# A change to a kernel

A Trainium2 kernel in Tile. Each change is traced through the code before it is run; then its result is given, and at the end why.

## The inputs

From the reference program:

~~~python
D_MODEL = 1024
BATCH = 1
SEQ = 1024
DEPTH = 1
N_META = 16
BLOCK = 128
META_PAD = BLOCK - N_META
RET_HEADS = 4
RET_DK = D_MODEL // 8
RET_DV = D_MODEL // 4
DIFF_HEADS = 8
DIFF_HD = D_MODEL // 16
DIFF_VD = 2 * DIFF_HD
CONV_WIDTH = D_MODEL
CONV_K = 3
N_BRANCH = 3
BRANCH_W = D_MODEL
D_FF = 4 * D_MODEL
EPS = 1e-6
NEG_INF = -1e30
IN_WIDTHS = (RET_HEADS * RET_DK, RET_HEADS * RET_DK, RET_HEADS * RET_DV, RET_HEADS * RET_DV,
             2 * DIFF_HEADS * DIFF_HD, 2 * DIFF_HEADS * DIFF_HD, DIFF_HEADS * DIFF_VD,
             CONV_WIDTH, CONV_WIDTH, CONV_WIDTH, N_BRANCH * D_MODEL)
D_IN = sum(IN_WIDTHS)
kernel_name = "hybrid_retention_diffattn_shortconv_block"
_drawn_inputs = setup_inputs
def setup_inputs(seed: int = 0) -> dict:
    key = jax.random.key(seed)
    ks = jax.random.split(key, 13)
    nrm = jax.random.normal
    f32 = jnp.float32
    return {
        "x": nrm(ks[0], (BATCH, SEQ, D_MODEL), f32),
        "meta_tokens": nrm(ks[1], (N_META, D_MODEL), f32),
        "norm1_w": 1.0 + 0.02 * nrm(ks[2], (DEPTH, D_MODEL), f32),
        "w_in": nrm(ks[3], (DEPTH, D_MODEL, D_IN), f32) * D_MODEL ** -0.5,
        "conv_w": nrm(ks[4], (DEPTH, CONV_K, CONV_WIDTH), f32) * CONV_K ** -0.5,
        "diff_lambda": 0.1 * nrm(ks[5], (DEPTH, 4, DIFF_HD), f32),
        "diff_subln_w": 1.0 + 0.02 * nrm(ks[6], (DEPTH, DIFF_VD), f32),
        "w_branch": nrm(ks[7], (DEPTH, N_BRANCH, BRANCH_W, D_MODEL), f32) * BRANCH_W ** -0.5,
        "w_out": nrm(ks[8], (DEPTH, D_MODEL, D_MODEL), f32) * D_MODEL ** -0.5,
        "norm2_w": 1.0 + 0.02 * nrm(ks[9], (DEPTH, D_MODEL), f32),
        "w_up": nrm(ks[10], (DEPTH, D_MODEL, D_FF), f32) * D_MODEL ** -0.5,
        "w_down": nrm(ks[11], (DEPTH, D_FF, D_MODEL), f32) * D_FF ** -0.5,
        "final_norm_w": 1.0 + 0.02 * nrm(ks[12], (D_MODEL,), f32),
    }
def setup_inputs(seed=0):
    import zlib
    import numpy as np
    out = dict(_drawn_inputs(seed))
    spreads = {}
    factors = {'diff_subln_w': 7.148, 'norm2_w': 3.545, 'final_norm_w': 2.875}
    for name, (base, spread) in spreads.items():
        noise = np.random.default_rng([zlib.crc32(name.encode()), seed]).standard_normal(out[name].shape)
        drawn = base * np.exp(spread * noise) if base else spread * noise
        out[name] = __import__('jax').numpy.asarray(drawn.astype(out[name].dtype))
    for name, factor in factors.items():
        out[name] = (out[name] * factor).astype(out[name].dtype)
    return out
~~~

## The kernel

This version passes the check below. Parts that the changes do not touch are left out, as marked.

~~~python
import math
from contextlib import ExitStack, nullcontext
import numpy as np
import concourse.bacc as bacc
import concourse.bass as bass
import concourse.tile as tile
from concourse import mybir
from concourse._compat import with_exitstack
from concourse.bass_utils import run_bass_kernel_spmd
F32 = mybir.dt.float32
F32R = mybir.dt.float32r
I32 = mybir.dt.int32
AF = mybir.ActivationFunctionType
ALU = mybir.AluOpType
P = 128
D = 1024
SEQ = 1024
META = 16
T = SEQ + META
KT = D // P
FF = 4 * D
EPS = 1e-6
NEG = -1e30
LAM_INIT = 0.8 - 0.6 * math.exp(-0.3 * 0)
RH = 4
DH = 8
G_RQ, G_RK, G_RV, G_RG = 0, 4, 8, 16
G_DQ, G_DK, G_DV = 24, 32, 40
G_CB, G_CC, G_CX, G_GATE = 48, 56, 64, 72
CH_ALL = ((0, 348), (348, 346), (694, 346))
CH_TOK = ((META, 512), (META + 512, 512))
CH_CONV = ((META - 2, 342), (META + 340, 342), (META + 682, 342))
V_N1, V_N2, V_FN, V_CONV, V_SUB = 0, 8, 16, 24, 48
R_GK, R_KD, R_KM, R_S, R_S2 = 0, 4, 8, 12, 16
C_Z, C_ID, C_MASK, C_RT = 0, T, T + P, T + 2 * P
C_W = T + 2 * P + 20
SLOTS = {"H": 16, "A": 6, "Q": 4, "B": 4, "S": 2, "C": 8, "t2": 7, "R": 1}
PSB = {"mm": 3, "s": 2, "t": 2, "o": 1}
TCK = dict(schedule_with_timeline_sim=True)
TURNS = ("mm", "s", "t", "mm", "s", "t", "mm")
LOE = (0, 1)
SQP = (2,)
SQL = 0
VL = 2
HP = 0
LAG = 1
POOLF = ((1, 2, 3, 5, 6, 7), (1, 3, 5, 7), (1, 5))
TAIL = ((0, 512), (512, 256), (768, 256))
ATT_WAITS = (0, 0, 1, 1, 1, 2, 2, 2, 1, 1, 2, 2)
RET_WAITS = (2, 1, 2, 1, 2, 1, 2, 1, 2)
def split_cols(n):
    k = max(1, -(-n // 512))
    out, c = [], 0
    for i in range(k):
        w = -(-(n - c) // (k - i))
        w += w % 2
        w = min(w, n - c)
        out.append((c, w))
        c += w
    return out
@with_exitstack
def trunk_kernel(ctx: ExitStack, tc, x, w_in, w_branch, w_out, w_up, w_down, w_down2, w_down3, vecs, lam_in, consts, y):
    nc = tc.nc
    PSUM = bass.MemoryType.PSUM
    mixers, gates = ExitStack(), ExitStack()
    cp = ctx.enter_context(tc.tile_pool(name="cp", bufs=1, side="left"))
    sm = mixers.enter_context(tc.tile_pool(name="sm", bufs=6, side="left"))
    ap = mixers.enter_context(tc.tile_pool(name="ap", bufs=1, side="left"))
    sp = mixers.enter_context(tc.tile_pool(name="sp", bufs=1, side="left"))
    xp = gates.enter_context(tc.tile_pool(name="xp", bufs=1, side="right"))
    wp = gates.enter_context(tc.tile_pool(name="wp", bufs=3, side="right"))
    ps = gates.enter_context(tc.tile_pool(name="ps", bufs=1, space=PSUM))
    dp = ctx.enter_context(tc.tile_pool(name="dp", bufs=1, space=bass.MemoryType.DRAM))
    uid = [0]
    def slot(tag, shape, dt=F32):
        uid[0] += 1
        return (xp if tag in ("H", "R", "t2") else sp).tile(shape, dt, tag=tag, bufs=SLOTS[tag], name=f"{tag}{uid[0]}")
    def bank(tag):
        uid[0] += 1
        return ps.tile([P, 512], F32, tag=tag, bufs=PSB[tag], name=f"p{tag}{uid[0]}")
    def small(shape, tag, dt=F32, bufs=4):
        uid[0] += 1
        return sm.tile(shape, dt, tag=tag, bufs=bufs, name=f"{tag}{uid[0]}")
    def dram(shape):
        uid[0] += 1
        return dp.tile(shape, F32, tag=f"d{uid[0]}", name=f"d{uid[0]}")
    v = nc.vector
    a = nc.scalar
    def f32(ap):
        return ap.bitcast(F32)
    cst = ap.tile([P, C_W], F32, name="cst")
    vec = cp.tile([P, 49], F32, name="vec")
    onesr = cp.tile([P, P], F32R, name="onesr")
    epst = cp.tile([P, 1], F32, name="epst")
    wsub = cp.tile([P, 1], F32, name="wsub")
    nlam = cp.tile([P, 1], F32, name="nlam")
    ma = [ap.tile([96, 256], F32R, name=f"ma{i}") for i in range(1)]
    vm = [ap.tile([96, P], F32R, name=f"vm{i}") for i in range(2)]
    ident = cst[:, C_ID:C_ID + P]
    mask = cst[:, C_MASK:C_MASK + P]
    zb = cst[:, C_Z:C_Z + T]
    def rt(col, h, n=P):
        return cst[0:n, C_RT + col + h:C_RT + col + h + 1]
    with tc.high_priority():
        a.preload_act_table_set("natural_log_exp_and_others")
    v.memset(epst, EPS)
    ones = f32(onesr)
    v.memset(ones, 1.0)
    for t in ma + vm:
        v.memset(f32(t), 0.0)
    def split(src, hi, lo, eng=None):
        a.copy(out=hi, in_=src)
        (eng or v).tensor_tensor(out=lo, in0=src, in1=f32(hi), op=ALU.subtract)
    HW = D // 2
    def weights(src, tag=None, lo_eng=nc.gpsimd):
        out = []
        with tc.high_priority():
            for z in range(2):
                uid[0] += 1
                raw = wp.tile([P, HW], F32, tag="raw", name=f"raw{uid[0]}")
                nc.sync.dma_start(out=raw, in_=src[:, z * HW:(z + 1) * HW])
                if tag is None:
                    hi = wp.tile([P, HW], F32R, tag="whi", name=f"whi{uid[0]}")
                    lo = wp.tile([P, HW], F32R, tag="wlo", name=f"wlo{uid[0]}")
                else:
                    both = slot(tag, [P, 2, HW], F32R)
                    hi, lo = both[:, 0], both[:, 1]
                split(raw, hi, lo, lo_eng)
                out.append((hi, lo))
        return out
    def kstep(pt, wt, xs, i, c0, w, start, stop):
        hi, lo = wt[i // 4]
        s = slice((i % 4) * P, (i % 4 + 1) * P)
        xh, xl = xs[i]
        nc.tensor.matmul(pt, lhsT=hi[:, s], rhs=xh[:, c0:c0 + w], start=start, stop=False)
        nc.tensor.matmul(pt, lhsT=hi[:, s], rhs=xl[:, c0:c0 + w], start=False, stop=False)
        nc.tensor.matmul(pt, lhsT=lo[:, s], rhs=xh[:, c0:c0 + w], start=False, stop=stop)
    turns = ["mm"]
    spin = [0]
    def next_bank():
        spin[0] += 1
        return bank(turns[spin[0] % len(turns)])
    def gemm(wt, xs, c0, w):
        pt = next_bank()[:, 0:w]
        n = len(xs)
        for i in range(n):
            kstep(pt, wt, xs, i, c0, w, i == 0, i == n - 1)
        return pt
    def gemm2(wt, xs):
        pts = [next_bank() for _ in range(2)]
        n = len(xs)
        for i in range(n):
            for j in range(2):
                kstep(pts[j], wt, xs, i, j * 512, 512, i == 0, i == n - 1)
        return pts
    def rstd_from(ssq, n, r, u):
        a.activation(out=r, in_=ssq, func=AF.Ln, scale=1.0 / n, bias=epst)
        a.activation(out=r, in_=r, func=AF.Exp, scale=-0.5)
        v.scalar_tensor_tensor(out=u, in0=ssq, scalar=n * EPS, in1=r, op0=ALU.add, op1=ALU.mult)
        v.scalar_tensor_tensor(out=u, in0=u, scalar=-0.5 / n, in1=r, op0=ALU.mult, op1=ALU.mult)
        v.scalar_tensor_tensor(out=r, in0=u, scalar=1.5, in1=r, op0=ALU.add, op1=ALU.mult)
        return r
    def split_scaled(src, scale, hi, lo):
        a.activation(out=hi, in_=src, func=AF.Copy, scale=scale)
        v.scalar_tensor_tensor(out=lo, in0=src, scalar=scale, in1=f32(hi), op0=ALU.mult, op1=ALU.subtract)
    xr = [slot("C", [P, T]) for _ in range(KT)]
    def load_x(ks):
        with tc.high_priority():
            for k in ks:
                nc.sync.dma_start(out=xr[k], in_=x[:, k, :])
    H = [(slot("H", [P, T], F32R), slot("H", [P, T], F32R)) for _ in range(KT)]
    R = slot("R", [P, T])
    def first_groups(g0, g1):
        load_x(range(0, 1))
        with tc.high_priority():
            nc.sync.dma_start(out=vec, in_=vecs)
        wts = [weights(w_in[g0], lo_eng=nc.vector if LOE[0] else nc.gpsimd)]
        load_x(range(1, 3))
# ... lines 179 to 181 left out
        def step(j, i):
            for (c0, w), pt in zip(CH_ALL, pts[j]):
                kstep(pt[:, 0:w], wts[j], H, i, c0, w, i == 0, i == KT - 1)
        def squares(k):
            a.activation(out=xr[k], in_=xr[k], func=AF.Square)
            if 0 < k < KT - 1:
                (nc.gpsimd if k in SQP else v).tensor_tensor(out=xr[0], in0=xr[0], in1=xr[k], op=ALU.add)
# ... lines 189 to 195 left out
        for k in range(KT - SQL, KT):
            squares(k)
        for (c0, w), tag in zip(CH_ALL, ("o", "t", "o")):
            c = slice(c0, c0 + w)
            ssq = bank(tag)[:, 0:w]
            v.tensor_tensor(out=xr[0][:, c], in0=xr[0][:, c], in1=xr[KT - 1][:, c], op=ALU.add)
            nc.tensor.matmul(ssq, lhsT=ones, rhs=xr[0][:, c], start=True, stop=True)
            with tc.high_priority() if HP > 1 else nullcontext():
                rstd_from(ssq, D, R[:, c], slot("t2", [P, w]))
        for k in range(KT - VL, KT):
            step(1, k)
        return [[pt[:, 0:w] for (c0, w), pt in zip(CH_ALL, pp)] for pp in pts]
    def scaled(out, pt, c0, w):
        v.tensor_tensor(out=out, in0=pt, in1=R[:, c0:c0 + w], op=ALU.mult)
    def lambdas():
        lamt = slot("t2", [P, 320])
        nc.sync.dma_start(out=lamt[:, 0:256], in_=lam_in)
        lp = lamt[:, 256:320]
        ls = small([P, 4], "ls", bufs=1)
        for i in range(2):
            v.tensor_tensor(out=lp, in0=lamt[:, i * 128:i * 128 + 64], in1=lamt[:, i * 128 + 64:i * 128 + 128], op=ALU.mult)
            v.tensor_reduce(out=ls[:, i:i + 1], in_=lp, axis=mybir.AxisListType.X, op=ALU.add)
        a.activation(out=ls[:, 2:4], in_=ls[:, 0:2], func=AF.Exp)
        v.tensor_tensor(out=nlam, in0=ls[:, 3:4], in1=ls[:, 2:3], op=ALU.subtract)
        v.tensor_scalar(out=nlam, in0=nlam, scalar1=-LAM_INIT, scalar2=None, op0=ALU.add)
        v.tensor_scalar(out=wsub, in0=vec[:, V_SUB:V_SUB + 1], scalar1=1.0 - LAM_INIT, scalar2=None, op0=ALU.mult)
    dT, cT, rT = (dram([P, KT, SEQ]) for _ in range(3))
    def meta_stack(dst, src, first, scale=None):
        n = src.shape[-1]
        hi_rows = (0, 64) if first else (0, 32)
# ... lines 226 to 236 left out
    def transpose_pairs(src, ncol, each):
        for half in range(2):
            tp = bank("t")
            for i in range(4):
                c0 = META + (half * 4 + i) * P
                nc.tensor.transpose(tp[:, i * P:(i + 1) * P], src[:, c0:c0 + P], ident)
            each(half, tp)
# ... lines 244 to 292 left out
    def diff_attn(h, ops):
# ... lines 294 to 297 left out
        def logits(b, m, st):
# ... lines 299 to 323 left out
            return pt
        def combine(p0, p1, st):
            rs = small([P, 2], "rs")
            v.reciprocal(out=rs, in_=st)
            v.tensor_scalar(out=p1, in0=p1, scalar1=rs[:, 1:2], scalar2=nlam, op0=ALU.mult, op1=ALU.mult)
            v.scalar_tensor_tensor(out=p0, in0=p0, scalar=rs[:, 0:1], in1=p1, op0=ALU.mult, op1=ALU.add)
# ... lines 330 to 360 left out
        def subnorm(g):
            oc = o32[:, g * 256:(g + 1) * 256]
            wk = slot("t2", [P, 2, 256])
            sq = slot("t2", [P, 2, 256], F32R)
            a.activation(out=wk[:, 0], in_=oc, func=AF.Square)
            split(wk[:, 0], sq[:, 0], sq[:, 1])
            ssq = bank("t")[:, 0:256]
            nc.tensor.matmul(ssq, lhsT=onesr, rhs=sq[:, 0], start=True, stop=False)
            nc.tensor.matmul(ssq, lhsT=onesr, rhs=sq[:, 1], start=False, stop=True)
            r = rstd_from(ssq, P, wk[:, 0], wk[:, 1])
            v.scalar_tensor_tensor(out=oc, in0=oc, scalar=wsub, in1=r, op0=ALU.mult, op1=ALU.mult)
# ... lines 372 to 443 left out
            def put_v(i, tp):
                split(tp.rearrange("p (c v) -> p c v", v=P), vt[i][0][:, :, z * P:(z + 1) * P], vt[i][1][:, :, z * P:(z + 1) * P])
# ... lines 446 to 474 left out
    def mm3(out, l, r, start, stop):
        nc.tensor.matmul(out, lhsT=l[0], rhs=r[0], start=start, stop=False)
        nc.tensor.matmul(out, lhsT=l[0], rhs=r[1], start=False, stop=False)
        nc.tensor.matmul(out, lhsT=l[1], rhs=r[0], start=False, stop=stop)
    def ret_core(h, ops, yt):
# ... lines 480 to 484 left out
        def put_k(i, tp):
            c = slice(i * 512, i * 512 + 512)
            a.activation(out=kth[:, c], in_=tp, func=AF.Copy, scale=rt(R_KD, h))
            v.scalar_tensor_tensor(out=ktl[:, c], in0=tp, scalar=rt(R_KD, h), in1=f32(kth[:, c]),
                                   op0=ALU.mult, op1=ALU.subtract)
# ... lines 490 to 496 left out
        for half in range(2):
# ... lines 498 to 516 left out
        def turn(c, ysb):
            tp = bank("t")
            for z in range(2):
                for j in range(2):
                    nc.tensor.transpose(tp[:, (2 * z + j) * P:(2 * z + j + 1) * P], ysb[:, j, z * P:(z + 1) * P], ident)
            for z in range(2):
                a.copy(out=yt[z][:, c * P:(c + 2) * P], in_=tp[:, z * 256:z * 256 + 256])
        pend = []
        for c in range(8):
# ... lines 526 to 542 left out
            if c % 2 == 1:
# ... lines 544 to 552 left out
                it = small([P, 2, 1], "it", dt=I32)
                v.tensor_scalar(out=it, in0=av.bitcast(I32), scalar1=1, scalar2=None, op0=ALU.logical_shift_right)
                v.tensor_scalar(out=it, in0=it, scalar1=-1, scalar2=0x5f3759df, op0=ALU.mult, op1=ALU.add)
                rr = it.bitcast(F32)
                tt = small([P, 2, 1], "tt")
                for _ in range(4):
                    v.tensor_tensor(out=tt, in0=rr, in1=rr, op=ALU.mult)
                    v.scalar_tensor_tensor(out=tt, in0=tt, scalar=-0.5, in1=av, op0=ALU.mult, op1=ALU.mult)
                    v.scalar_tensor_tensor(out=rr, in0=tt, scalar=1.5, in1=rr, op0=ALU.add, op1=ALU.mult)
                v.tensor_scalar(out=rr, in0=rr, scalar1=rt(R_S, h), scalar2=None, op0=ALU.mult)
                for j in range(2):
                    v.tensor_scalar(out=ysb[:, j], in0=ysb[:, j], scalar1=mv[:, j, 0:1], scalar2=rr[:, j],
                                    op0=ALU.subtract, op1=ALU.mult)
                pend.append((c - 1, ysb))
            yield RET_WAITS[1 + c]
            if c % 2 == 0 and pend:
                turn(*pend.pop(0))
        turn(*pend.pop(0))
    def chain(*gens):
        for g in gens:
            yield from g
    def weave(core, fill):
        for n in core:
            for _ in range(n):
                next(fill, None)
        for _ in fill:
            pass
    late = []
    box = []
    for _ in diff_dense(0, box):
        pass
    for h in range(DH):
        ops = box.pop(0)
        nxt = diff_dense(h + 1, box) if h + 1 < DH else ret_dense(0, box)
        weave(diff_attn(h, ops), chain(nxt, conv(h)))
    prev = None
    for h in range(RH):
        for t in late:
            t()
        late.clear()
        ops = box.pop(0)
        yt = []
        fill = []
        if prev is not None:
            fill.append(ret_gate(h - 1, prev))
        if h + 1 < RH:
# ... lines 599 to 601 left out
    for _ in ret_gate(RH - 1, prev):
# ... lines 603 to 605 left out
    pa = ctx.enter_context(tc.tile_pool(name="pa", side="left", **reuse))
    mp = ctx.enter_context(tc.tile_pool(name="mp", side="left", **reuse))
    RING = {"raw": 10, "w": 5, "t": 6, "g": 3, "k": 2, "X": 16}
    def half(i):
        return slice(i * 512, (i + 1) * 512)
    def temp(tag, shape, dt=F32):
        uid[0] += 1
        return (mp if tag in ("raw", "w") else mq).tile(shape, dt, tag=tag, bufs=RING[tag], name=f"{tag}{uid[0]}")
    def opnd(first, shape):
        uid[0] += 1
        pool, n = (pa, 8) if first else (pb, 6)
        return pool.tile(shape, F32R, tag="op", bufs=n, name=f"op{uid[0]}")
    ORDER = ("B11", "B21", "T1", "B22", "T2", "T3", "T4")
    PLAIN = {"B11": (0, 0), "B21": (1, 0), "B22": (1, 1)}
    BR = ((2, cT), (1, dT), (0, rT))
    GD = {br: dram([P, KT, SEQ]) for br, _ in BR}
    READY = ORDER[:5]
    TD = {br: {n: dram([P, 2, 4, 512] if n in READY else [P, 4, 512]) for n in ORDER} for br, _ in BR}
    def ready(br, k, n, src):
        w = temp("w", [P, 2, 512], F32R)
        split(src, w[:, 0], w[:, 1])
        nc.gpsimd.dma_start(out=TD[br][n][:, :, k], in_=f32(w))
    def branch_sums(br, k):
        src = dict(BR)[br]
        b = {}
        for z in range(2):
            for j in range(2):
                b[z, j] = temp("raw", [P, 512])
                nc.sync.dma_start(out=b[z, j], in_=src[:, 4 * z + k, half(j)])
        for n, zj in PLAIN.items():
            ready(br, k, n, b[zj])
        t1 = temp("raw", [P, 512])
        v.tensor_tensor(out=t1, in0=b[0, 1], in1=b[0, 0], op=ALU.subtract)
        t3, t2, t4 = b[1, 1], b[0, 0], b[1, 0]
        v.tensor_tensor(out=t3, in0=t3, in1=b[0, 1], op=ALU.subtract)
        v.tensor_tensor(out=t2, in0=t2, in1=t3, op=ALU.add)
        v.tensor_tensor(out=t4, in0=t4, in1=t2, op=ALU.subtract)
        for n, t in (("T3", t3), ("T4", t4)):
            nc.gpsimd.dma_start(out=TD[br][n][:, k], in_=t)
        ready(br, k, "T1", t1)
        ready(br, k, "T2", t2)
    turns[:] = TURNS
    last_sig = None
    SET = {}
    sums_todo = [(br, k) for br, _ in BR for k in range(4)]
    for n, (br, f) in enumerate((br, f) for br, _ in BR for f in range(KT)):
        wt = weights(w_in[G_GATE + br * KT + f], lo_eng=v)
        for c0, w in CH_TOK:
            pt = gemm(wt, H, c0, w)
            gt = slot("t2", [P, 512])
            scaled(gt, pt, c0, w)
            last_sig = a.activation(out=gt, in_=gt, func=AF.Sigmoid)
            nc.gpsimd.dma_start(out=GD[br][:, f, c0 - META:c0 - META + w], in_=gt)
        if n % 2 == 1:
            branch_sums(*sums_todo.pop(0))
        if 10 <= n < 18 and n % 2 == 0:
            name = ORDER[(n - 10) // 2]
            SET[name] = [opnd(True, [P, 4, 512]) for _ in range(2)]
            for z in range(2):
                nc.sync.dma_start(out=f32(SET[name][z]), in_=TD[2][name][:, z])
    gates.close()
    pb = ctx.enter_context(tc.tile_pool(name="pb", side="right", **reuse))
    mq = ctx.enter_context(tc.tile_pool(name="mq", side="right", **reuse))
    p8 = ctx.enter_context(tc.tile_pool(name="p8", space=PSUM, **reuse))
    def acc_bank():
        uid[0] += 1
        return p8.tile([P, 512], F32, tag="b", bufs=8, name=f"pb{uid[0]}")
    LP, LL = 2, 3
    steps = []
    work = {}
    fetch = {}
    soon = {}
    def at(table, s, fn):
        table.setdefault(s, []).append(fn)
    class Quad:
        def __init__(self, srcs, nk, B, use, pre=False):
            self.srcs, self.nk, self.B, self.use, self.pre = srcs, nk, B, use, pre
            self.A = [[None, None] for _ in range(7)]
            self.raw = {}
            self.kept = {}
        def fill(self, i):
            for p in range(2):
                t = temp("raw", [P, 512])[:, 0:self.nk * P]
                nc.sync.dma_start(out=t, in_=self.srcs[p][i])
                self.raw[p, i] = t
        def load(self, i):
            if i < 2:
                self.fill(i)
            if i == 2:
                for z in ((0, 1, 2, 3) if self.pre else (2, 3)):
                    self.fill(z)
        def op(self, i, p, src):
            w = temp("w", [P, 2, 512], F32R)[:, :, 0:self.nk * P]
            split(src, w[:, 0], w[:, 1])
            self.A[i][p] = (w[:, 0], w[:, 1])
        def prep(self, i, half):
            r = self.raw
            comb = lambda d, x0, x1, o: v.tensor_tensor(out=d, in0=x0, in1=x1, op=o)
            for p in range(2) if half == 0 else ():
                if i == 2:
                    s1 = r[p, 4] = temp("raw", [P, 512])[:, 0:self.nk * P]
                    comb(s1, r[p, 2], r[p, 3], ALU.add)
                elif i == 3:
                    comb(r[p, 4], r[p, 4], r[p, 0], ALU.subtract)
                    comb(r[p, 1], r[p, 1], r[p, 4], ALU.subtract)
                elif i == 5:
                    comb(r[p, 0], r[p, 0], r[p, 2], ALU.subtract)
            self.op(i, half, r[half, (0, 1, 4, 1, 4, 0, 3)[i]])
        def pe(self, i, p):
            if i == 0:
                self.kept["ch", p] = acc_bank()
            if i == 1 or i == 2:
                self.kept["pt", p] = acc_bank()
            pt = self.kept["pt" if i in (1, 2, 3) else "ch", p]
            more = i >= 3
            w, b, nk = self.A[i][p], self.B[ORDER[i]], self.nk
            for k in range(nk):
                s = slice(k * P, (k + 1) * P)
                first = k == 0 and not more
                nc.tensor.matmul(pt, lhsT=w[0][:, s], rhs=b[0][:, k], start=first, stop=False, skip_group_check=True)
                nc.tensor.matmul(pt, lhsT=w[0][:, s], rhs=b[1][:, k], start=False, stop=False, skip_group_check=True)
                nc.tensor.matmul(pt, lhsT=w[1][:, s], rhs=b[0][:, k], start=False, stop=k == nk - 1, skip_group_check=True)
        def keep(self, pt):
            t = temp("t", [P, 512])
            a.copy(out=t, in_=pt)
            return t
        def copy(self, i, p):
            K = self.kept
            if i == 2:
                K["p5", p] = self.keep(K["pt", p])
            elif i == 4:
                K["u2", p] = self.keep(K["ch", p])
            elif i == 5:
                self.add(K["ch", p], K["p5", p])
        def add(self, pt, sb):
            v.tensor_tensor(out=sb, in0=pt, in1=sb, op=ALU.add)
        def evac(self, i, p):
            K = self.kept
            if i == 0:
                K["p1", p] = self.keep(K["ch", p])
            elif i == 1:
                self.add(K["pt", p], K["p1", p])
                self.use(p, 0, 0, K["p1", p])
            elif i == 4:
                self.add(K["pt", p], K["u2", p])
                self.use(p, 0, 1, K["u2", p])
            elif i == 5:
                self.use(p, 1, 1, K["p5", p])
            elif i == 6:
                self.use(p, 1, 0, K["ch", p])
    def open_op(B, name, nk, left):
        if nk == 4:
            B[name] = (opnd(left, [P, 4, 512]), opnd(left, [P, 4, 512]))
        else:
            both = opnd(left, [P, 2, 2, 512])
            B[name] = (both[:, 0], both[:, 1])
    G = nc.gpsimd
    def turn_over(L, B, nk, source, in_parts, left_names):
        def load(name, z):
            if z == 0:
                open_op(B, name, nk, name in left_names)
            G.dma_start(out=f32(B[name][z]), in_=source(name)[:, z])
        whole = []
        for i, name in enumerate(ORDER):
            if name in in_parts:
                for z in range(2):
                    at(fetch, L + i + 1 + z, lambda name=name, z=z: load(name, z))
            else:
                at(fetch, L + i + 1, lambda name=name: whole_load(name))
                whole += [(name, k) for k in range(nk)]
        def whole_load(name):
            open_op(B, name, nk, name in left_names)
            G.dma_start(out=f32(B[name][1]), in_=source(name))
        def split_op(name, k):
            oh, ol = B[name]
            split(f32(ol[:, k]), oh[:, k], ol[:, k])
        n0 = 7 - len(whole) // nk
        for n, (name, k) in enumerate(whole):
            at(work, L + n0 + 3 + n // 3 * (1 if nk == 4 else 2), lambda name=name, k=k: split_op(name, k))
    def product_step(q, i):
        steps.append((lambda: q.load(i), lambda p: q.prep(i, p), lambda p: q.pe(i, p), lambda p: q.evac(i, p), lambda p: q.copy(i, p)))
    def pairs_of(w, quad):
        return [[w[2 * p + r][:, half(z)] for r in range(2) for z in range(2)] for p in (2 * quad, 2 * quad + 1)]
    M = {}
    FIRST = ORDER[:4]
    SETS = {2: SET, 1: {}, 0: {}}
    for n, (br, _) in enumerate(BR):
        for quad in range(2):
            L = len(steps)
            gt = {}
            def gate_load(r, j, br=br, quad=quad, gt=gt):
                for p in range(2):
                    gt[p, r, j] = temp("g", [P, 512])
                    nc.sync.dma_start(out=gt[p, r, j], in_=GD[br][:, 4 * quad + 2 * p + r, half(j)])
            def use(p, r, j, src, br=br, quad=quad, gt=gt):
                f = 4 * quad + 2 * p + r
                g = gt[p, r, j]
                if br == 2:
                    M[f, j] = temp("X", [P, 512])
                    v.tensor_tensor(out=M[f, j], in0=src, in1=g, op=ALU.mult)
                else:
                    v.tensor_tensor(out=g, in0=src, in1=g, op=ALU.mult)
                    v.tensor_tensor(out=M[f, j], in0=M[f, j], in1=g, op=ALU.add)
            for s, (r, j) in ((-1, (0, 0)), (2, (0, 1)), (4, (1, 1)), (5, (1, 0))):
                at(fetch, L + s, lambda r=r, j=j, fn=gate_load: fn(r, j))
            q = Quad(pairs_of(w_branch[br * KT:(br + 1) * KT], quad), 4, SETS[br], use)
            for i in range(7):
                product_step(q, i)
        if n < 2:
            nxt = BR[n + 1][0]
            turn_over(L, SETS[nxt], 4, lambda name, nxt=nxt: TD[nxt][name], READY, FIRST)
    def last_load(name):
        open_op(SET, name, 4, False)
        if name in READY:
            for z in range(2):
                G.dma_start(out=f32(SET[name][z]), in_=TD[2][name][:, z])
        else:
            G.dma_start(out=f32(SET[name][1]), in_=TD[2][name])
    def last_split(name):
        oh, ol = SET[name]
        for k in range(4):
            split(f32(ol[:, k]), oh[:, k], ol[:, k])
    for i, name in enumerate(ORDER[4:]):
        at(fetch, i, lambda name=name: last_load(name))
        if name not in READY:
            at(work, 2 + i, lambda name=name: last_split(name))
    MO = {}
    KO = (0, 1, 2, 3, 4, 6, 5, 7)
    def merged(f, js):
        if f not in MO:
            MO[f] = opnd(True, [P, 2, SEQ])
        for j in js:
            split(M[f, j], MO[f][:, 0, half(j)], MO[f][:, 1, half(j)])
    for s, todo in ((3, ((0, (0, 1)), (1, (0, 1)))), (4, ((2, (0, 1)), (3, (0, 1)))), (5, ((4, (0,)), (6, (0,)))),
                    (8, ((4, (1,)), (6, (1,)))), (9, ((5, (1,)), (7, (1,))))):
        for f, js in todo:
            at(work, L + s, lambda f=f, js=js: merged(f, js))
    at(soon, L + 7, lambda: [merged(f, (0,)) for f in (5, 7)])
    S0 = len(steps)
    X2 = {}
    xd = dram([P, KT, SEQ])
    xin, sq, acc, R2 = {}, {}, {}, {}
    class Out:
        def __init__(self, j, f):
            self.j, self.f = j, f
            self.w = []
        def load(self):
            self.raw = [temp("raw", [P, 512]) for _ in range(2)]
            for z in range(2):
                nc.sync.dma_start(out=self.raw[z], in_=w_out[self.f][:, half(z)])
        def load_x(self):
            self.x = temp("g", [P, 512])
            nc.sync.dma_start(out=self.x, in_=x[:, self.f, META + self.j * 512:META + self.j * 512 + 512])
        def prep(self, z):
            w = temp("w", [P, 2, 512], F32R)
            split(self.raw[z], w[:, 0], w[:, 1])
            self.w.append(w)
        def pe(self, p):
            if p == 0:
                self.pt = acc_bank()
            for n in range(4 * p, 4 * p + 4):
                k = KO[n]
                wt, s = self.w[k // 4], slice(k % 4 * P, k % 4 * P + P)
                mh, ml = MO[k][:, 0, half(self.j)], MO[k][:, 1, half(self.j)]
                nc.tensor.matmul(self.pt, lhsT=wt[:, 0, s], rhs=mh, start=n == 0, stop=False)
                nc.tensor.matmul(self.pt, lhsT=wt[:, 0, s], rhs=ml, start=False, stop=False)
                nc.tensor.matmul(self.pt, lhsT=wt[:, 1, s], rhs=mh, start=False, stop=n == 7)
        def evac(self, p):
            if p == 0:
                return
            f, j = self.f, self.j
            xc = X2[f, j] = temp("X", [P, 512])
            v.tensor_tensor(out=xc, in0=self.pt, in1=self.x, op=ALU.add)
            if f == 0:
                acc[j] = temp("k", [P, 512])
                a.activation(out=acc[j], in_=xc, func=AF.Square)
            else:
                sq[j] = temp("t", [P, 512])
                a.activation(out=sq[j], in_=xc, func=AF.Square)
                if f < KT - 1:
                    v.tensor_tensor(out=acc[j], in0=acc[j], in1=sq[j], op=ALU.add)
        def store(self):
            G.dma_start(out=xd[:, self.f, half(self.j)], in_=X2[self.f, self.j])
    for j in range(2):
        for f in range(KT):
            o = Out(j, f)
            s = len(steps)
            at(fetch, s - 2, o.load_x)
            at(fetch, s + 1, o.store)
            steps.append((o.load, o.prep, o.pe, o.evac, lambda p: None))
    def token_scale(j):
        ssq = acc_bank()
        nc.tensor.matmul(ssq, lhsT=ones, rhs=acc[j], start=True, stop=False)
        nc.tensor.matmul(ssq, lhsT=ones, rhs=sq[j], start=False, stop=True)
        R2[j] = rstd_from(ssq, D, temp("k", [P, 512]), temp("t", [P, 512]))
    US = {}
    U_LEFT = ORDER[3:]
    def blk(z, j, k):
        return X2[4 * z + k, j]
    def normalise(z, j, k):
        xc = blk(z, j, k)
        f = 4 * z + k
        v.scalar_tensor_tensor(out=xc, in0=xc, scalar=vec[:, V_N2 + f:V_N2 + f + 1], in1=R2[j], op0=ALU.mult, op1=ALU.mult)
    def up_ops(name, src, ks):
        if name not in US:
            open_op(US, name, 4, name in U_LEFT)
        for k in ks:
            split(blk(*src, k), US[name][0][:, k], US[name][1][:, k])
    def up_plain(name, ks):
        for k in ks:
            normalise(*PLAIN[name], k)
        up_ops(name, PLAIN[name], ks)
    def differ(dst, x0, x1, ks=range(4)):
        for k in ks:
            v.tensor_tensor(out=blk(*dst, k), in0=blk(*x0, k), in1=blk(*x1, k), op=ALU.subtract)
    def up_t1(ks):
        for k in ks:
            normalise(0, 1, k)
        differ((0, 1), (0, 1), (0, 0), ks)
        up_ops("T1", (0, 1), ks)
    E0 = len(steps)
    mid = {S0 + 9: lambda: token_scale(0), E0: lambda: token_scale(1)}
    for n, name in enumerate(ORDER[:2]):
        for z in range(2):
            at(work, S0 + 10 + 2 * n + z, lambda name=name, z=z: up_plain(name, (2 * z, 2 * z + 1)))
    def up_norm(name):
        for k in range(4):
            normalise(*PLAIN[name], k)
    for n, fn in ((1, lambda: up_t1((0, 1))), (2, lambda: up_t1((2, 3))), (3, lambda: up_norm("B22")),
                  (4, lambda: up_ops("B22", (1, 1), range(4))), (5, lambda: differ((1, 1), (1, 1), (0, 1))),
                  (6, lambda: up_ops("T2", (1, 1), range(4))), (6, lambda: differ((0, 0), (1, 1), (0, 0))),
                  (7, lambda: up_ops("T3", (0, 0), range(4))), (7, lambda: differ((1, 0), (1, 0), (1, 1))),
                  (8, lambda: up_ops("T4", (1, 0), range(4)))):
        at(work, E0 + n, fn)
    BLOCKS = ((0, 4), (4, 4), (8, 4), (12, 2))
    U_READY = ("B11", "B21")
    UD = [{name: dram([P, 2, n, 512] if name in U_READY else [P, n, 512]) for name in ORDER} for _, n in BLOCKS]
    UL = [dram([P, SEQ]) for _ in range(4)]
    FIRST_U = ["g", "g", "g", "k"]
    now = [0]
    def up_use(pair):
        U = {}
        def put(dst, src):
            at(fetch, now[0] + 1, lambda: G.dma_start(out=dst, in_=src))
        def store(name, *src):
            for b, (p0, n) in enumerate(BLOCKS):
                if p0 <= pair < p0 + n:
                    if len(src) == 1:
                        put(UD[b][name][:, pair - p0], src[0])
                    else:
                        for z in range(2):
                            put(UD[b][name][:, z, pair - p0], src[z])
        def use(p, r, j, src):
            if pair in (4, 5) and (r, j) == (0, 0):
                u = src
            else:
                u = temp(FIRST_U[pair] if pair < 4 and (r, j) == (0, 0) else "X", [P, 512])
            U[r, j] = u
            a.activation(out=u, in_=src, func=AF.Relu)
            a.activation(out=u, in_=u, func=AF.Square)
            if pair >= 14:
                put(UL[2 * (pair - 14) + r][:, half(j)], u)
                return
            if (r, j) == (1, 1):
                store("B22", u)
            if (r, j) == (1, 0):
                at(work, now[0] + 3 + 3 * p, sums)
        def sums():
            t3, t2, t4 = (temp("X", [P, 512]) for _ in range(3))
            v.tensor_tensor(out=t3, in0=U[1, 1], in1=U[0, 1], op=ALU.subtract)
            v.tensor_tensor(out=t2, in0=t3, in1=U[0, 0], op=ALU.add)
            v.tensor_tensor(out=U[0, 1], in0=U[0, 1], in1=U[0, 0], op=ALU.subtract)
            v.tensor_tensor(out=t4, in0=U[1, 0], in1=t2, op=ALU.subtract)
            for name, t in (("T1", U[0, 1]), ("T3", t3), ("T2", t2), ("T4", t4)):
                store(name, t)
            for name in U_READY:
                u, h = U[PLAIN[name]], temp("X", [P, 512])
                split(u, h.bitcast(F32R), u.bitcast(F32R))
                store(name, h, u)
        return use
    ups = []
    for q in range(8):
        uses = [up_use(p) for p in (2 * q, 2 * q + 1)]
        ups.append(Quad(pairs_of(w_up, q), 4, US, lambda p, r, j, src, uses=uses: uses[p](p, r, j, src), pre=q < 3))
    for q, i in [(q, i) for q in range(3) for i in range(2)] + [(q, i) for q in range(3) for i in range(2, 7)] + \
            [(q, i) for q in range(3, 8) for i in range(7)]:
        product_step(ups[q], i)
    DS = [{} for _ in BLOCKS]
    D0 = len(steps)
    XR = {}
    def load_res(p, r, j):
        XR[2 * p + r, j] = temp("X", [P, 512])
        nc.sync.dma_start(out=XR[2 * p + r, j], in_=xd[:, 2 * p + r, half(j)])
    for quad in range(2):
        for s, (r, j) in ((-2, (0, 0)), (-1, (1, 1)), (0, (0, 1)), (2, (1, 0))):
            for p in range(2):
                at(fetch, D0 + 7 * quad + s, lambda p=2 * quad + p, r=r, j=j: load_res(p, r, j))
    def down_use(p, r, j, src):
        xc = XR[2 * p + r, j]
        v.tensor_tensor(out=xc, in0=src, in1=xc, op=ALU.add)
    for b, (p0, nk) in enumerate(BLOCKS):
        turn_over(len(steps) - 7, DS[b], nk, lambda name, b=b: UD[b][name], U_READY, U_LEFT)
        for quad in range(2):
            srcs = []
            for fp in (2 * quad, 2 * quad + 1):
                w = w_down[4 * b + fp] if nk == 4 else w_down2[fp]
                srcs.append([w[:, (2 * r + z) * nk * P:(2 * r + z + 1) * nk * P] for r in range(2) for z in range(2)])
            q = Quad(srcs, nk, DS[b], lambda p, r, j, src, quad=quad: down_use(2 * quad + p, r, j, src))
            for i in range(7):
                product_step(q, i)
    us, wts = [], []
    def last_u(j):
        both = opnd(True, [P, 2, SEQ])
        G.dma_start(out=f32(both[:, 1]), in_=UL[j])
        us.append((both[:, 0], both[:, 1]))
    def last_u_split(j):
        for i in range(2):
            split(f32(us[j][1][:, half(i)]), us[j][0][:, half(i)], us[j][1][:, half(i)])
    def last_w(fp):
        w = opnd(False, [P, 2, 2, HW])
        pair = []
        for z in range(2):
            raw = temp("raw", [P, HW])
            nc.sync.dma_start(out=raw, in_=w_down3[fp][:, z * HW:(z + 1) * HW])
            split(raw, w[:, z, 0], w[:, z, 1])
            pair.append((w[:, z, 0], w[:, z, 1]))
        wts.append(pair)
    N = len(steps)
    for j in range(4):
        at(fetch, N - 12 + j, lambda j=j: last_u(j))
        at(work, N - 9 + 2 * j, lambda j=j: last_u_split(j))
        at(work, (N - 8 + 2 * j) if j < 3 else N, lambda j=j: last_w(j))
    with tc.issue_after(getattr(last_sig, "ins", last_sig)):
        a.preload_act_table_set("natural_log_exp_and_others")
    with tc.manual_schedule():
        for s in range(-LL, N + 2):
            now[0] = s
            if 0 < s <= N:
                steps[s - 1][4](1)
                steps[s - 1][3](0)
                steps[s - 1][3](1)
            for fn in soon.get(s, ()):
                fn()
            if 0 <= s < N:
                steps[s][2](0)
                if s in mid:
                    mid[s]()
                steps[s][2](1)
            if 0 <= s + LP < N:
                steps[s + LP][1](0)
            if 0 <= s < N:
                steps[s][4](0)
            if 0 <= s + LP < N:
                steps[s + LP][1](1)
            for fn in work.get(s, ()):
                fn()
            if 0 <= s + LL < N:
                steps[s + LL][0]()
            for fn in fetch.get(s, ()):
                fn()
    def last_down(c0, w):
        acc = None
        j, c = c0 // 512, slice(c0 % 512, c0 % 512 + w)
        for f in range(KT):
            pt = acc_bank()[:, 0:w]
            for i in range(4):
                kstep(pt, [wts[f // 2][f % 2]], us, i, c0, w, i == 0, i == 3)
            xc = XR[f, j][:, c]
            v.tensor_tensor(out=xc, in0=pt, in1=xc, op=ALU.add)
            sq = temp("t", [P, w])
            a.activation(out=sq, in_=xc, func=AF.Square)
            if f == 0:
# ... lines 1078 to 1082 left out
        ssq = acc_bank()[:, 0:w]
        nc.tensor.matmul(ssq, lhsT=ones, rhs=acc, start=True, stop=False)
        nc.tensor.matmul(ssq, lhsT=ones, rhs=sq, start=False, stop=True)
        r = rstd_from(ssq, D, temp("t", [P, w]), temp("t", [P, w]))
        n = 2
        for k2 in range(KT // n):
            ot = f32(opnd(False, [P, n, w]))
            for k in range(n):
                eng = nc.gpsimd if (n * k2 + k) % 8 in POOLF[TAIL.index((c0, w))] else v
                eng.tensor_tensor(out=ot[:, k], in0=XR[n * k2 + k, j][:, c], in1=r, op=ALU.mult)
            nc.sync.dma_start(out=y[:, n * k2:n * k2 + n, c0:c0 + w], in_=ot)
            yield
    pieces = [last_down(c0, w) for c0, w in TAIL]
    for _ in range(KT):
        next(pieces[0])
    for done, cur in zip(pieces, pieces[1:]):
        for f in range(KT):
            next(cur)
            if f >= LAG:
                next(done, None)
        for _ in done:
            pass
    for _ in pieces[-1]:
        pass
def shape_consts():
    i = np.arange(P, dtype=np.float64)[:, None]
    j = np.arange(T, dtype=np.float64)[None, :]
    dist = META + 7 * P + i - j
    z = np.where(dist >= 0, -dist, NEG)
    ident = np.eye(P)
    mask = (np.arange(P)[None, :] >= np.arange(P)[:, None]).astype(np.float64)
    cols = np.zeros((P, 20))
    r = np.arange(P, dtype=np.float64)
# ... lines 1116 to 1124 left out
def tile_cols(w):
    k, n = w.shape
    return np.ascontiguousarray(w.reshape(k // P, P, n // P, P).transpose(2, 1, 0, 3)).reshape(n // P, P, k)
def kernel(x, meta_tokens, norm1_w, w_in, conv_w, diff_lambda, diff_subln_w, w_branch, w_out,
# ... lines 1129 to 1137 left out
    wd = w_down[0].reshape(16, 2, P, 4, 2, P)
    blocks = lambda p0, n, m: wd[p0:p0 + n * m].reshape(m, n, 2, P, 4, 2, P).transpose(0, 4, 3, 5, 2, 1, 6).reshape(m * 4, P, 4 * n * P)
    arrays = {
        "xt": xt.reshape(KT, P, T).transpose(1, 0, 2),
# ... lines 1142 to 1154 left out
    aps = [nc.dram_tensor(k, t.shape, F32, kind="ExternalInput").ap() for k, t in arrays.items()]
    out = nc.dram_tensor("y", (P, KT, SEQ), F32, kind="ExternalOutput").ap()
# ... lines 1157 to 1162 left out
~~~

## The check

Each version is built for the chip and then run in the instruction-level simulator with its race detector on. The run must end, and the outputs must be finite and agree with the reference within bounds. A version can fail by a data race, a semaphore race, a deadlock, NaN or inf, wrong values, a read of memory that it has not written, or a refusal by the build. The simulator fills memory that was never written with NaN and refuses most reads of bytes that still belong to an earlier tile. Tile gives a tile its slot at its first write; tiles of one tag take their slots in the order in which the code first writes them, while other ready work may be reordered; a deadlock over slots is found when the kernel is built.

## Change 1, to the kernel above

~~~diff
--- before.py
+++ after.py
@@ -112,13 +112,14 @@
         a.copy(out=hi, in_=src)
         (eng or v).tensor_tensor(out=lo, in0=src, in1=f32(hi), op=ALU.subtract)
     HW = D // 2
+    last_load = [None]
     def weights(src, tag=None, lo_eng=nc.gpsimd):
         out = []
         with tc.high_priority():
             for z in range(2):
                 uid[0] += 1
                 raw = wp.tile([P, HW], F32, tag="raw", name=f"raw{uid[0]}")
-                nc.sync.dma_start(out=raw, in_=src[:, z * HW:(z + 1) * HW])
+                last_load[0] = nc.sync.dma_start(out=raw, in_=src[:, z * HW:(z + 1) * HW])
                 if tag is None:
                     hi = wp.tile([P, HW], F32R, tag="whi", name=f"whi{uid[0]}")
                     lo = wp.tile([P, HW], F32R, tag="wlo", name=f"wlo{uid[0]}")
@@ -656,13 +657,14 @@
             scaled(gt, pt, c0, w)
             last_sig = a.activation(out=gt, in_=gt, func=AF.Sigmoid)
             nc.gpsimd.dma_start(out=GD[br][:, f, c0 - META:c0 - META + w], in_=gt)
-        if n % 2 == 1:
-            branch_sums(*sums_todo.pop(0))
-        if 10 <= n < 18 and n % 2 == 0:
-            name = ORDER[(n - 10) // 2]
-            SET[name] = [opnd(True, [P, 4, 512]) for _ in range(2)]
-            for z in range(2):
-                nc.sync.dma_start(out=f32(SET[name][z]), in_=TD[2][name][:, z])
+        with tc.issue_after(getattr(last_load[0], "ins", last_load[0])):
+            if n % 2 == 1:
+                branch_sums(*sums_todo.pop(0))
+            if 10 <= n < 18 and n % 2 == 0:
+                name = ORDER[(n - 10) // 2]
+                SET[name] = [opnd(True, [P, 4, 512]) for _ in range(2)]
+                for z in range(2):
+                    nc.sync.dma_start(out=f32(SET[name][z]), in_=TD[2][name][:, z])
     gates.close()
     pb = ctx.enter_context(tc.tile_pool(name="pb", side="right", **reuse))
     mq = ctx.enter_context(tc.tile_pool(name="mq", side="right", **reuse))
@@ -779,9 +781,9 @@
         def split_op(name, k):
             oh, ol = B[name]
             split(f32(ol[:, k]), oh[:, k], ol[:, k])
-        n0 = 7 - len(whole) // nk
-        for n, (name, k) in enumerate(whole):
-            at(work, L + n0 + 3 + n // 3 * (1 if nk == 4 else 2), lambda name=name, k=k: split_op(name, k))
+        turns = [5] + [6] * 3 + [7] * 2 + [8] * 2 + [9] * 2 + [10] * 4 + [11] * 6
+        for n, (name, k) in zip(turns[len(turns) - len(whole):], whole):
+            at(work, L + n, lambda name=name, k=k: split_op(name, k))
     def product_step(q, i):
         steps.append((lambda: q.load(i), lambda p: q.prep(i, p), lambda p: q.pe(i, p), lambda p: q.evac(i, p), lambda p: q.copy(i, p)))
     def pairs_of(w, quad):
@@ -939,22 +941,26 @@
         at(work, E0 + n, fn)
     BLOCKS = ((0, 4), (4, 4), (8, 4), (12, 2))
     U_READY = ("B11", "B21")
-    UD = [{name: dram([P, 2, n, 512] if name in U_READY else [P, n, 512]) for name in ORDER} for _, n in BLOCKS]
-    UL = [dram([P, SEQ]) for _ in range(4)]
+    U_PARTS = [U_READY if n == 4 else ORDER for _, n in BLOCKS]
+    UD = [{name: dram([P, 2, n, 512] if name in U_PARTS[b] else [P, n, 512]) for name in ORDER} for b, (_, n) in enumerate(BLOCKS)]
+    UL = [dram([P, 2, SEQ]) for _ in range(4)]
     FIRST_U = ["g", "g", "g", "k"]
     now = [0]
     def up_use(pair):
         U = {}
         def put(dst, src):
             at(fetch, now[0] + 1, lambda: G.dma_start(out=dst, in_=src))
-        def store(name, *src):
-            for b, (p0, n) in enumerate(BLOCKS):
-                if p0 <= pair < p0 + n:
-                    if len(src) == 1:
-                        put(UD[b][name][:, pair - p0], src[0])
-                    else:
-                        for z in range(2):
-                            put(UD[b][name][:, z, pair - p0], src[z])
+        b = min(pair // 4, 3)
+        def in_parts(u, dst):
+            h = temp("X", [P, 512])
+            split(u, h.bitcast(F32R), u.bitcast(F32R))
+            put(dst(0), h)
+            put(dst(1), u)
+        def store(name, u):
+            if name in U_PARTS[b]:
+                in_parts(u, lambda z: UD[b][name][:, z, pair - 4 * b])
+            else:
+                put(UD[b][name][:, pair - 4 * b], u)
         def use(p, r, j, src):
             if pair in (4, 5) and (r, j) == (0, 0):
                 u = src
@@ -964,24 +970,22 @@
             a.activation(out=u, in_=src, func=AF.Relu)
             a.activation(out=u, in_=u, func=AF.Square)
             if pair >= 14:
-                put(UL[2 * (pair - 14) + r][:, half(j)], u)
+                at(work, now[0] + 1, lambda: in_parts(u, lambda z: UL[2 * (pair - 14) + r][:, z, half(j)]))
                 return
-            if (r, j) == (1, 1):
+            if (r, j) == (1, 1) and "B22" not in U_PARTS[b]:
                 store("B22", u)
             if (r, j) == (1, 0):
-                at(work, now[0] + 3 + 3 * p, sums)
+                at(work, now[0] + 3 + (2 if pair >= 12 else 3) * p, sums)
         def sums():
             t3, t2, t4 = (temp("X", [P, 512]) for _ in range(3))
             v.tensor_tensor(out=t3, in0=U[1, 1], in1=U[0, 1], op=ALU.subtract)
             v.tensor_tensor(out=t2, in0=t3, in1=U[0, 0], op=ALU.add)
             v.tensor_tensor(out=U[0, 1], in0=U[0, 1], in1=U[0, 0], op=ALU.subtract)
             v.tensor_tensor(out=t4, in0=U[1, 0], in1=t2, op=ALU.subtract)
-            for name, t in (("T1", U[0, 1]), ("T3", t3), ("T2", t2), ("T4", t4)):
+            for name, t in (("T1", U[0, 1]), ("T3", t3), ("T2", t2), ("T4", t4), ("B11", U[0, 0]), ("B21", U[1, 0])):
                 store(name, t)
-            for name in U_READY:
-                u, h = U[PLAIN[name]], temp("X", [P, 512])
-                split(u, h.bitcast(F32R), u.bitcast(F32R))
-                store(name, h, u)
+            if "B22" in U_PARTS[b]:
+                store("B22", U[1, 1])
         return use
     ups = []
     for q in range(8):
@@ -997,14 +1001,14 @@
         XR[2 * p + r, j] = temp("X", [P, 512])
         nc.sync.dma_start(out=XR[2 * p + r, j], in_=xd[:, 2 * p + r, half(j)])
     for quad in range(2):
-        for s, (r, j) in ((-2, (0, 0)), (-1, (1, 1)), (0, (0, 1)), (2, (1, 0))):
+        for s, (r, j) in ((0, (0, 0)), (2, (0, 1)), (3, (1, 1)), (4, (1, 0))):
             for p in range(2):
                 at(fetch, D0 + 7 * quad + s, lambda p=2 * quad + p, r=r, j=j: load_res(p, r, j))
     def down_use(p, r, j, src):
         xc = XR[2 * p + r, j]
         v.tensor_tensor(out=xc, in0=src, in1=xc, op=ALU.add)
     for b, (p0, nk) in enumerate(BLOCKS):
-        turn_over(len(steps) - 7, DS[b], nk, lambda name, b=b: UD[b][name], U_READY, U_LEFT)
+        turn_over(len(steps) - 7, DS[b], nk, lambda name, b=b: UD[b][name], U_PARTS[b], U_LEFT)
         for quad in range(2):
             srcs = []
             for fp in (2 * quad, 2 * quad + 1):
@@ -1016,11 +1020,8 @@
     us, wts = [], []
     def last_u(j):
         both = opnd(True, [P, 2, SEQ])
-        G.dma_start(out=f32(both[:, 1]), in_=UL[j])
+        G.dma_start(out=f32(both), in_=UL[j])
         us.append((both[:, 0], both[:, 1]))
-    def last_u_split(j):
-        for i in range(2):
-            split(f32(us[j][1][:, half(i)]), us[j][0][:, half(i)], us[j][1][:, half(i)])
     def last_w(fp):
         w = opnd(False, [P, 2, 2, HW])
         pair = []
@@ -1033,8 +1034,7 @@
     N = len(steps)
     for j in range(4):
         at(fetch, N - 12 + j, lambda j=j: last_u(j))
-        at(work, N - 9 + 2 * j, lambda j=j: last_u_split(j))
-        at(work, (N - 8 + 2 * j) if j < 3 else N, lambda j=j: last_w(j))
+        at(work, (N - 16 + j) if j < 3 else N - 1, lambda j=j: last_w(j))
     with tc.issue_after(getattr(last_sig, "ins", last_sig)):
         a.preload_act_table_set("natural_log_exp_and_others")
     with tc.manual_schedule():
~~~

### Trace

1. The hunks, in order.
 - `last_load = [None]`; `weights` records its sync-queue DMA in it.
 - The gate loop wraps `branch_sums` and the `SET` loads in `tc.issue_after(...)`.
 - `turn_over`: the `work` steps of `split_op` come from a table, `turns`.
 - `U_PARTS`: block 3 stores all seven operands as hi/lo pairs; `UL` becomes [P, 2, SEQ].
 - `up_use`: `in_parts` takes an extra "X" tile per split; `sums` for odd `p` moves for pairs 12 and up.
 - `load_res` runs at offsets 0, 2, 3, 4 instead of -2, -1, 0, 2.
 - `last_u` loads both halves and `last_u_split` goes. `last_w` moves from N-8, N-6, N-4, N to N-16, N-15, N-14, N-1, using "raw" (10 slots) and "op" on the right (6 slots).

2. Does the later `def last_load(name)` break `weights`? Both names live in `trunk_kernel`. The last call of `weights` is in the gate loop, and the `def` runs after that loop. The deferred lambdas `last_load(name)` run in the manual schedule, when the name holds the function. The order of the lines closes it.

3. Can the new edge form a cycle? Each trip calls `weights(...)` before the wrapped block. The edge runs from that earlier sync DMA to later sync DMAs. The weight DMA needs a "raw" slot of `wp` freed by earlier splits, which do not read `branch_sums` data. No loop back is visible.

4. `turns` inside `turn_over` is a local and does not touch the list that `next_bank` reads. It has 1+3+2+2+2+4+6 = 20 entries.
 - Four-wide down block: five whole names × 4 = 20. T1 gets 5,6,6,6; B22 7,7,8,8; T2 9,9,10,10; T3 10,10,11,11; T4 four 11s. Loads are at L+3 to L+7, before the splits. The matmuls that read them are at L+9 (T1), L+10, L+11, L+12 and L+13, and `work` at s precedes `pe` at s+1. T2 finishes at L+10, T3 and T4 at L+11.
 - Branch: 8 items take the last 8 entries, 10,10 and six 11s; the reads are at L+12 and L+13.
 - Block 3: `whole` is empty and the slice `turns[20:]` is empty.
 All splits precede their reads.

5. Values in `sums`. t3, t2, T1 and t4 are computed first. `split(u, h, u)` then overwrites `u` with its low part, for T1, T3, T2, T4, B11, B21, and B22 last. Nothing afterwards reads those sums as full values. For pairs 12 and 13, `pair - 4 * b` is 0 and 1 in `UD[3][name]`, shape [P, 2, 2, 512]; `source(name)[:, z]` gives [P, 2, 512], which matches `both[:, z]`. `UL[...][:, z, half(j)]` is filled for every z, r and j, and `f32(both)` has the same shape. Each `put` is traced before the load that reads its DRAM tile.

6. Does "X" (16 slots) hold the new tiles? Quad 6 starts at D0-14, and its (1,0) use is at D0-7, so `sums` for p=0 runs at D0-4. Live then: eight `U` tiles of pairs 12 and 13, and two of pairs 14 and 15 from D0-5. `sums` adds 3 and its seven splits add seven `h`: 20 in all. The reads that free the `h` are `put` DMAs at fetch D0-3, later in code order. They sit on the GpSimd queue, though, and need only an already finished split, while the waiting `a.copy` is on ScalarE. With independent engine queues the DMAs can free slots while ScalarE waits. A strictly global order would lock here; the printed code does not settle which applies.

7. `load_res`: the first XR tiles come at fetch D0. The first `down_use` of a quad is called at quad start + 2, and those of (0,1), (1,1), (1,0) at +5, +6, +7; the loads at 0, 2, 3, 4 are traced earlier. Late `in_parts` of pairs 14 and 15 end with puts at D0+2, so XR can take all 16 slots afterwards.

8. `last_w` slots in "op". Block 3 has nk = 2, so B11, B21 and T1 take one right slot each; three are left for `last_w(0..2)`. The fourth, at N-1, comes after B11's last read at N-7. This fits.

9. `last_w` slots in "raw". Block 3's first quad starts at N-14, so `prep(i)` runs at N-16+i and `load(i)` at N-17+i, after `work` of the same step. The previous quad's `prep(6)` is at N-17, so its raws are done.
 - N-17: `load(0)` takes 2.
 - N-16: `last_w(0)` takes 2 and its own splits release them; `load(1)` brings the quad to 4.
 - N-15: `last_w(1)` likewise; `load(2)` fills indices 2 and 3 for both p: 8 live.
 - N-14: `prep(2, 0)` takes `s1 = r[p, 4] = temp("raw", ...)` for both p: 10 live.
 Then `work` at N-14 runs `last_w(2)`, which asks for an eleventh.

10. Is one of the ten free by then? `r[p,0]` is read at i=3 and i=5, `r[p,1]` at i=3, `r[p,2]` at i=5, `r[p,3]` at i=6, and `r[p,4]` at i=3 and i=4. None has had its last read. The earliest release is `r[p,1]` in `prep(3)`, at N-13.

11. Can `prep(3)` overtake? It uses `comb` on VectorE and `split` on ScalarE and VectorE. `last_w(2)` puts its own `split(raw, ...)` on the same two engines ahead of it, and that split waits for the DMA into the missing slot. The Trainium skill's page on PSUM calls the ScalarE and VectorE queues strict FIFO, and this stretch is inside `tc.manual_schedule()`. So the DMA waits for `prep(3)`, `prep(3)` waits behind the split, and the split waits for the DMA. Unlike step 6, the release is on the blocked engines themselves.

12. The old placing agrees. For the second quad, `s1` is taken at N-7, and the old calls were at N-8 (4 live), N-6 (after `prep(3)` freed two) and N-4. They skipped the full step; the new N-14 is that same step of the first quad.

13. Weighed: names, shapes, values and operand order close. The certain shortage is "raw" at N-14, ten live tiles and an eleventh requested ahead of every release on the same engines; "X" at D0-4 is a possible earlier shortage of the same kind. The forecast is a slot deadlock found at build. The remaining doubt is whether the manual schedule lets `prep(3)` go first.

Verdict before the run: it deadlocks (chance of passing: 20 in 100).

### Result

The version deadlocked.

~~~text
DeadlockException: Deadlock detected!
Tile raw3688_21517 (needed by I-21518, InstDMACopy from kernel.py::1030) is waiting for a slot of tag 'raw' of pool 'mp' (bufs=10); all of that tag's slots are held by raw3659_21377, raw3660_21379, raw3668_21430, raw3669_21432, raw3676_21479, raw3677_21481, raw3678_21483, raw3679_21485, raw3683_21506, raw3684_21508.
If the tiles on a line above must be live at the same time, raise bufs= for their tag or give some of them another tag.
  line 1157, in kernel: with tile.TileContext(nc, **TCK) as tc:
~~~

## Trying a fix

Step 9 found this fault. The ten holders are two tiles each from `load(0)` and `load(1)`, four from `load(2)` and the two `s1` tiles; `raw3688_21517` is the first tile of `last_w(2)` at N-14. That call has to follow releases by `prep(3)`.

~~~diff
--- before.py
+++ after.py
@@ -1035,5 +1035,5 @@
     for j in range(4):
         at(fetch, N - 12 + j, lambda j=j: last_u(j))
-        at(work, (N - 16 + j) if j < 3 else N - 1, lambda j=j: last_w(j))
+        at(work, (N - 16, N - 15, N - 12, N - 1)[j], lambda j=j: last_w(j))
     with tc.issue_after(getattr(last_sig, "ins", last_sig)):
         a.preload_act_table_set("natural_log_exp_and_others")
~~~

By `work` at N-12, `prep(3)` has freed two "raw" tiles and `prep(4)` two more, so six live plus two make eight of ten. The next quad loads at N-10. The "op" count stays six, and `wts` keeps its order. The scheduler reached N-14, so the "X" shortage at D0-4 apparently did not lock. A race or wrong value hidden by the build failure remains possible, but the traced operands agree. Chance of passing: 86 in 100.

The patched version passed the check.

The run confirms that moving `last_w(2)` alone ends the deadlock, and that nothing it hid fails the check; the patched version was not run on a chip. The patch cures the fault: N-12 lies after real releases. It gives up two steps of that call's earlier start, while the other three calls keep the change's steps. By the count of the code, N-13, with eight live and two more, would also fit. So the call did not have to follow `prep(3)`, as the try says: at N-15, before `load(2)`, four tiles of the quad are live, and both calls' four would fit there too. Neither placing was run.

## Why change 1 failed

The deciding rule is the message's own: a tile cannot be placed while all slots of its tag are held. Here the earliest release, in `prep(3)`, is traced after the waiting `last_w(2)` and runs on the engines of that call's split. Before the change, the `last_w` calls fell in the second quad at N-8 and N-6, on either side of its full step N-7, then at N-4 and N. At most eight tiles were live beside a call's two.

On a chip. The build stops while the instructions are being ordered, so no program exists and nothing reaches a chip.

The trace in hindsight. The forecast was right. Steps 9 and 10 decided it, and both hold. Step 11 leaned on how the manual schedule orders work, which no printed line settles; the deadlock bears it out. The "X" shortage of step 6 was left open; the patched version keeps those lines and passes, so it is no deadlock. The changes checked in steps 2 to 5, 7 and 8 also stand in the patched version, save the step of `last_w(2)`.

To carry over. When a load is moved to another step of a software pipeline, recount the live tiles of its tag at that exact step, temporaries included. Where they leave no slot, check that a release can run without waiting behind the new request.
